# A change to a kernel

A Trainium2 kernel in raw Bass. Each change is traced through the code before it is run; then its result is given, and at the end why.

## The inputs

From the reference program:

~~~python
D_MODEL = 1024
BATCH = 1
SEQ = 256
DEPTH = 1
HEAD_DIM = 64
NSA_HEADS = 8
NSA_KV_GROUPS = 2
NSA_HPG = NSA_HEADS // NSA_KV_GROUPS
NSA_WIDTH = NSA_HEADS * HEAD_DIM
NSA_KV_WIDTH = NSA_KV_GROUPS * HEAD_DIM
CMP_LEN = 32
CMP_STRIDE = 16
CMP_HIDDEN = 2 * HEAD_DIM
SLC_BLOCK = 64
SLC_TOPN = 16
WINDOW = 512
MOBA_HEADS = 8
MOBA_WIDTH = MOBA_HEADS * HEAD_DIM
MOBA_BLOCK = 256
MOBA_TOPK = 3
TOTAL_HEADS = NSA_HEADS + MOBA_HEADS
Q_CHUNK = 32
RMS_EPS = 1e-6
COL_WIDTHS = (NSA_WIDTH, 6 * NSA_KV_WIDTH, 3 * NSA_HEADS, NSA_WIDTH, 3 * MOBA_WIDTH, MOBA_WIDTH, 2 * D_MODEL)
IN_COLS = NSA_WIDTH + 6 * NSA_KV_WIDTH + 3 * NSA_HEADS + NSA_WIDTH + 3 * MOBA_WIDTH + MOBA_WIDTH + 2 * D_MODEL
GRID_W = 64
CTX_LEN = 256
H_A = 8
KV_A = 2
G_A = H_A // KV_A
DH_A = 64
WINDOW_2 = 128
BLOCK = 128
BAND = BLOCK + 2 * WINDOW_2
H_B = 8
NOPE_B = 64
ROPE_B = 32
V_B = 64
Q_RANK = 384
KV_RANK = 256
MLA_SCALE = (NOPE_B + ROPE_B) ** -0.5
W_QA = H_A * DH_A
W_KA = KV_A * DH_A
def setup_inputs(seed=0):
    out = dict(first_inputs(seed))
    for name, value in second_inputs(seed + 1).items():
        if name != "x":
            out[name + "_2"] = value
    return out
def setup_inputs(seed=0):
    import zlib
    import numpy as np
    out = dict(_drawn_inputs(seed))
    spreads = {}
    factors = {'cmp_pe_k': 8.0,
     'ctx_2': 4.127,
     'b_mod_2': 8.0,
     'norm_attn_2': 8.0,
     'norm_ffn_2': 8.0,
     'sink_2': 8.0,
     'q_norm_2': 8.0,
     'kv_norm_2': 8.0,
     'w_q_up_2': 4.202}
    for name, (base, spread) in spreads.items():
        noise = np.random.default_rng([zlib.crc32(name.encode()), seed]).standard_normal(out[name].shape)
        drawn = base * np.exp(spread * noise) if base else spread * noise
        out[name] = __import__('jax').numpy.asarray(drawn.astype(out[name].dtype))
    for name, factor in factors.items():
        out[name] = (out[name] * factor).astype(out[name].dtype)
    return out
~~~

## The kernel

This version passes the check below. Parts that the changes do not touch are left out, as marked.

~~~python
from contextlib import ExitStack
import numpy as np
import concourse.bass as bass
from concourse import mybir
F32 = mybir.dt.float32
F32R = mybir.dt.float32r
ALU = mybir.AluOpType
ACT = mybir.ActivationFunctionType
AX_X = mybir.AxisListType.X
P = 128
S = 256
TOK = S // P
D = 1024
KC = D // P
# ... lines 15 to 17 left out
SLOT = 4096
SBUF_START = 16512
SBUF_END = 229344
N_CMP = 15
# ... lines 22 to 25 left out
KA, VA, CKV, CQ, KR = 512, 640, 768, 1024, 1408
# ... lines 27 to 31 left out
CAP = 32
EG = 4
NG = E // EG
STREAM = (["W0", "W1", "W2", "W3", "W4", "M0", "WC", "W5", "M1", "W6", "M2", "W7", "M3", "W8", "M4", "W9", "M5",
           "WA", "M6", "W10", "M7", "W11", "M8", "WB", "M9", "C0", "M10", "WO0", "M11", "WO1", "C1", "KU0",
           "X2", "X1", "X0", "QU", "KU1", "OUT0", "OUT1"]
# ... lines 38 to 63 stand in the diff
TAIL = ["ou00", "ou01", "ou10", "rT00", "rT01", "ou11", "rT10", "rT11", "lg1", "ls1", "afT", "slT", "gx0", "gx1"]
ROUTER = {"xT10": 2, "xT11": 3, "rT00": 2, "rT01": 3, "rT10": 4, "rT11": 5, "lg0": 6, "ls0": 7, "lg1": 6, "ls1": 7}
GROUPS = [name for name in DENSE + TAIL if name not in ROUTER]
BANK_OF = {name: n % 2 for n, name in enumerate(GROUPS)} | ROUTER
assert BANK_OF["gx0"] == 0 and BANK_OF["gx1"] == 1
ORDER = DENSE + ["lg0", "ls0"] + TAIL
USE_OF = {name: sum(BANK_OF[m] == BANK_OF[name] for m in ORDER[:n + 1]) for n, name in enumerate(ORDER)}
MOD_AFTER = {"qb1": 0, "cT": 1, "za0": 2, "za1": 3, "cO1": 4, "gA11": 5, "wa10": 6, "wa11": 7,
             "gB10": 8, "gB11": 9, "ck1": 10, "wb11": 11}
LAST_USE = {"W0": "qa1", "W1": "kvs", "W2": "va1", "W3": "qb1", "W4": "kb1", "W5": "vb1", "W6": "za1", "W7": "zb1",
            "W8": "gA10", "W9": "gA11", "W10": "gB10", "W11": "gB11", "WA": "wa11", "WB": "wb11", "WC": "cH",
            "C0": "ck1", "C1": "cc1", "KU0": "ckv11", "WO0": "wo10", "WO1": "wo11", "X2": "xa12", "X1": "xa11",
# ... lines 76 to 78 left out
ROUND_AFTER = {name: r for r, name in enumerate(
    ["qb0", "qb1", "kb0", "kb1", "vb0", "vb1", "za0", "za1", "zb0", "zb1", "gA00", "gA10", "gA01", "gA11"])}
def schedule():
    out = []
    for name in DENSE:
        for k in range(1, len(SPLIT)):
            if LAST_USE[SPLIT[k - 1]] == name and SPLIT[k] not in SPLIT_AFTER.values():
# ... lines 86 to 89 left out
        if name in SPLIT_AFTER:
            k = SPLIT.index(SPLIT_AFTER[name])
# ... lines 92 to 98 left out
        if name in MOD_AFTER:
            out.append(("mod", MOD_AFTER[name]))
# ... lines 101 to 118 left out
def build(nc, A, out):
    ctx = ExitStack()
    with ctx:
        def sem(name):
            return ctx.enter_context(nc.semaphore(name))
        placed = {}
        def sb(name, cols):
            start = max((a + 4 * n for a, n in placed.values()), default=SBUF_START)
            assert start + 4 * cols <= SBUF_END
            placed[name] = (start, cols)
            return nc.alloc_sbuf_tensor_at(name, [P, cols], F32, offset=start)
        def parts_at(name, where, start, cols):
            return nc.alloc_sbuf_tensor_at(name, [P, cols], F32R, offset=placed[where][0] + 4 * start)
        ring = sb("ring", 2 * SLOT)
        parts = sb("parts", 2 * SLOT)
        x_sb = sb("x_sb", TOK * D)
        tz = sb("tz", 4096)
        turned = tz[:, 0:2048]
        zz = tz[:, 2048:4096]
        rows = sb("rows", TOK * D)
        tabs = sb("tabs", 4096)
# ... lines 140 to 154 stand in the diff
            return v.rearrange(pattern, **sizes) if pattern else v
        def tiny(cols):
            a = used.get("small", 0)
# ... lines 158 to 160 left out
        def slot(name):
            b = BUFFER[STREAM.index(name)]
            if b < 2:
                return ring[:, b * SLOT:(b + 1) * SLOT]
            if b < 4:
                return parts[:, (b - 2) * SLOT:(b - 1) * SLOT]
            return {4: qk, 5: tabs, 6: mo, 7: vvc}[b][:, 0:SLOT]
# ... lines 168 to 178 stand in the diff
        weight_parts = parts_at("weight_parts", "parts", 0, 2 * SLOT)
        u_parts = parts_at("u_parts", "tz", 0, 2048)
        x_parts = parts_at("x_parts", "rows", 0, 2048)
        ml_parts = parts_at("ml_parts", "tabs", 2048, 2048)
        hl_parts = parts_at("hl_parts", "tz", 2048, 2048)
# ... lines 184 to 189 left out
        uT = turned[:, :].rearrange("p (c s) -> p c s", c=KC)
        uhigh, xlow, mlow, hlow = (t_[:, :].rearrange("p (c s) -> p c s", c=KC)
# ... lines 192 to 195 left out
        u32 = view(mo, 2048, 2048, "p (c s) -> p c s", c=KC)
# ... lines 197 to 232 left out
        hcT = zz[:, :].rearrange("p (c s) -> p c s", c=KC)
# ... lines 234 to 241 left out
        gG = view(vc, 3072, 1024)
        gF = view(vc, 4096, 1024)
# ... lines 244 to 251 left out
        wB = view(modr, 0, 1024, "p (t k) -> p t k", t=TOK)
        oT = zz[:, :].rearrange("p (c s) -> p c s", c=KC)
        soft_at = [view(modr, 1024, 512), view(pt, 1024, 512), view(sp, 0, 512), view(sp, 512, 512)]
        pT = [view(where, 0, 2048, "p (b i q) -> p b i q", b=2, i=4) for where in (mo, rows)]
        mod = modr[:, :].rearrange("p (r n) -> p r n", r=3)
# ... lines 257 to 264 stand in the diff
        hA = view(sp, 512, 512)
        hT = view(sp, 1024, 512)
        yE = view(pt, 0, 1024)
        gcol = tiny(KC)
        nat = tiny(KC)
        nff = tiny(KC)
        modc = tiny(96)
        mc = modc.rearrange("p (v q) -> p v q", v=2)
# ... lines 273 to 275 left out
        iota = tiny(CAP)
        wr = tiny(KC * 32).rearrange("p (c e) -> p c e", c=KC)
        fold = tiny(E)
        cc = tiny(2 * KC)
        ccE = tiny(2 * KC)
        csil = tiny(KC * 32).rearrange("p (c v) -> p c v", c=KC)
# ... lines 282 to 295 left out
        scl = tiny(4 * KC).rearrange("p (i c) -> p i c", i=4)
# ... lines 297 to 306 left out
        bank = [ctx.enter_context(nc.psum_tensor(f"bank{i}", [P, 512], F32)) for i in range(8)]
        DB = [bank[i] for i in (0, 1, 3, 4, 5, 6, 7, 2)]
        MB = bank[2]
        SB = bank[3:5]
        TB = bank[5:7]
        VB = bank[7]
        OB = (VB, MB)
        S4 = (bank[3], bank[4], bank[0], bank[1])
        def score_bank(u):
            s = u // 2
            return S4[(2 * (s - 1) if s else 0) % 4 + u % 2]
        slot_in = [sem(f"slot_in{i}") for i in range(BUFFERS)]
# ... lines 319 to 324 stand in the diff
        early_in = sem("early_in")
        gain_in = sem("gain_in")
        u_split = sem("u_split")
# ... lines 328 to 332 left out
        wmask_in = sem("wmask_in")
        bias_in = [sem(f"bias_in{i}") for i in range(2)]
        fin_in = sem("fin_in")
# ... lines 336 to 385 left out
        x2_ready = sem("x2_ready")
# ... lines 387 to 399 left out
        e_y2 = sem("e_y2")
# ... lines 401 to 405 left out
        def D_(name):
            return DB[BANK_OF[name]]
        def filled(eng, name):
            eng.wait_ge(d_ready[BANK_OF[name]], USE_OF[name])
        def kept(eng, name):
            eng.wait_ge(d_free[BANK_OF[name]], USE_OF[name])
# ... lines 412 to 427 left out
        def released(eng, name):
            if name in SPLIT:
                eng.wait_ge(split_v, 4 * SPLIT.index(name) + 4)
# ... lines 431 to 434 left out
            else:
                group, part = name[1:].split(".")
                eng.wait_ge(e_used, 12 * int(group) + 4 * "GUD".index(name[0]) + int(part) + 1)
# ... lines 438 to 443 left out
        def over(t, n):
            return t.rearrange("p (n k) -> p n k", n=1).to_broadcast([P, n, t.shape[1]])
# ... lines 446 to 460 left out
        def unit_turned(eng, u, copy):
# ... lines 462 to 465 left out
            return copy(pT[u // 4 % 2][:, b, :, q * P:(q + 1) * P],
# ... lines 467 to 473 left out
        def _(eng):
            stream = A["stream"]
            for t in range(TOK):
                eng.dma_start(xn[:, t, :], A["x"][t * P:(t + 1) * P, :]).then_inc(x_in[t], 16)
            for n, name in enumerate(STREAM):
                b = BUFFER[n]
                before = [k for k in range(n) if BUFFER[k] == b]
                if n >= N_DENSE and b == 4 and before[-1] < N_DENSE:
                    filled(eng, "kx2")
                    filled(eng, "kx3")
                elif before:
                    released(eng, STREAM[before[-1]])
                elif b == 4:
                    eng.wait_ge(scores, len(UNITS))
                elif b in (2, 3):
                    filled(eng, LAST_USE[SPLIT[-1]])
                elif b == 5:
# ... lines 491 to 503 stand in the diff
                        eng.dma_start(both[0][:, :, h], both[1][:, :, h]).then_inc((slot_in[b], last_in)[h], 16)
                if name == "W2":
                    eng.dma_start(tabs[:, 0:8 * CAUSAL], A["nsa_table"]).then_inc(nsa_table_in, 16)
                    eng.dma_start(tabs[:, 3072:3584], A["mod_bias"][:, 0:512]).then_inc(bias_in[0], 16)
                if name == "W9":
                    kept(eng, "cO1")
                    eng.dma_start(cn, A["ctx"].rearrange("(t p) d -> p t d", p=P)).then_inc(ctx_in, 16)
                    eng.dma_start(post, A["norm_post"].to_broadcast([P, D])).then_inc(post_in, 16)
                    eng.dma_start(gG, A["mod_bias"][:, 512:1536]).then_inc(bias_in[1], 16)
# ... lines 513 to 519 left out
        def _(eng):
# ... lines 521 to 526 left out
            eng.dma_start(ident[:, :], A["ident"]).then_inc(early_in, 16)
            eng.dma_start(gcol, A["norm_pre"]).then_inc(gain_in, 16)
            def copy(dst, src, name=None, scale=1.0):
                ins = act.activation(dst, src, ACT.Copy, scale=scale)
                if name:
                    leave(ins, name)
                return ins
            n_sq = [0]
            def sum_squares(src, k, junk):
                if n_sq[0]:
                    eng.wait_ge(squares, n_sq[0])
                act.activation(junk, src, ACT.Square, accum_out=ss[:, k:k + 1]).then_inc(squares, 1)
                n_sq[0] += 1
            for t in range(TOK):
                eng.wait_ge(x_in[t], 16)
                sum_squares(xn[:, t, :], t, pt[:, 0:D])
            def load_constants():
                for dst, name in constants:
                    eng.dma_start(dst, A[name]).then_inc(const_in, 16)
                eng.dma_start(sink, A["sink"].to_broadcast([P, 8])).then_inc(const_in, 16)
# ... lines 547 to 566 left out
            for kind, n in SCHEDULE:
                if kind == "split":
# ... lines 569 to 574 left out
                    copy(quarter(weight_parts, name, q), quarter(slot(name), name, q)).then_inc(split_a, 1)
# ... lines 576 to 587 left out
                elif kind == "turn":
# ... lines 589 to 592 left out
                    copy(ptn[:, u % 2, 0, :], TB[0][:, 0:CAUSAL]).then_inc(turned_a, 1)
                elif kind == "dense":
# ... lines 595 to 604 left out
                    elif name == "xT11":
                        for h in range(2):
                            kept(eng, f"xT0{h}")
                            kept(eng, f"xT1{h}")
                            copy(uhigh[:, 4 * h:4 * h + 4, :], u32[:, 4 * h:4 * h + 4, :]).then_inc(high_ready, 1)
# ... lines 610 to 618 left out
                    elif name in ("va0", "va1"):
                        filled(eng, name)
                        t = int(name[2])
                        copy(vv[:, S * t:S * t + S], D_(name)[:, 0:S])
# ... lines 623 to 626 left out
                    elif name == "kvs":
                        kept(eng, "kvc")
                        for g in range(2):
                            src = kvT[64 * g:64 * g + 64, :, :]
                            eng.dma_start(kv2[0:64, :, g, :], src).then_inc(kv2_in, 16)
                            eng.dma_start(kv2[64:128, :, g, 0:S - 1], src[:, :, 1:S]).then_inc(kv2_in, 16)
# ... lines 633 to 643 left out
                    elif name == "cH":
                        filled(eng, name)
                        copy(cW, D_(name)[:, 0:P], name)
# ... lines 647 to 652 left out
                    elif name == "cP":
                        filled(eng, name)
                        copy(cPT, D_(name)[:, :].rearrange("p (i q) -> p i q", i=4), name)
                    elif name[:3] in ("yaT", "ybT"):
                        filled(eng, name)
                        t = int(name[3])
                        copy((yaT if name[1] == "a" else ybT)[:, :, t * P:(t + 1) * P], D_(name)[:, :].rearrange("p (c s) -> p c s", c=4), None, 0.5)\
                            .then_inc(high_ready, 1)
                    elif name[:2] == "mT":
                        filled(eng, name)
                        t, h = int(name[2]), int(name[3])
                        copy(uhigh[:, 4 * h:4 * h + 4, t * P:(t + 1) * P],
                             D_(name)[:, :].rearrange("p (c s) -> p c s", c=4), None, 0.5).then_inc(high_ready, 1)
# ... lines 666 to 671 stand in the diff
                        copy(uhigh[:, 4:8, t * P:(t + 1) * P], hfull[:, 4:8, t * P:(t + 1) * P]).then_inc(high_ready, 1)
                    elif name in ("ck0", "ck1"):
                        filled(eng, name)
                        copy(pc[:, int(name[2]), 0:256], D_(name)[:, 0:256], name)
                    elif name in ("cc0", "cc1"):
                        filled(eng, name)
                        t = int(name[2])
                        copy(pc[:, t, 256:544], D_(name)[:, 0:288], name)
                        kept(eng, name)
                        sum_squares(pc[:, t, 256:512], 6 + t, pt[:, 0:256])
                    elif name[:2] == "wo":
                        filled(eng, name)
                        t, h = int(name[2]), int(name[3])
                        copy(rn[:, t, 512 * h:512 * h + 512], D_(name)[:, :], name)
                        if h == 1:
                            kept(eng, f"wo{t}0")
                            kept(eng, name)
                            sum_squares(rn[:, t, :], 4 + t, sp[:, 0:D])
# ... lines 690 to 702 stand in the diff
                        w = 512 if h < 2 else 416
                        copy(px[:, t, 512 * h:512 * h + w], D_(name)[:, 0:w], name)
                        if h == 1:
# ... lines 706 to 709 left out
                    elif name in ("qwT0", "qwT1"):
                        filled(eng, name)
                        t = int(name[3])
                        copy(qwT[:, :, t * P:(t + 1) * P], D_(name)[:, :].rearrange("p (j s) -> p j s", j=4), name,
                             HD ** -0.5)
                    elif name[:2] == "qu":
# ... lines 716 to 718 left out
                        copy(qcat[:, t, :, :].rearrange("p h d -> p (h d)")[:, 480 * h:480 * h + w], D_(name)[:, 0:w], name)
                    elif name[:3] in ("ckv", "xkv"):
# ... lines 721 to 723 left out
                        src = D_(name)[:, :].rearrange("p (h d) -> p h d", h=4)
                        copy(kcat[:, tk, 4 * h:4 * h + 4, 0:NOPE], src[:, :, 0:64])
                        leave(copy(vm[:, tk, 4 * h:4 * h + 4, :], src[:, :, 64:128]), name)
                        if name == "ckv11":
                            eng.wait_ge(x1_ready, 2)
                            sum_squares(xn[:, 1, :], 9, sp[:, 0:D])
                    elif name[:2] in ("qm", "kx", "kc") and int(name[2]) % 2 == 0:
                        filled(eng, name)
                        copy(mla_turned(name), D_(name)[0:QK, :].rearrange("p (h s) -> p h s", h=2), name)
            def finished(p):
                eng.wait_ge(u_pv, p + 1)
                copy(oT[:, p, :], OB[p % 2][:, 0:S]).then_inc(u_out, 1)
            for s in range(2, 17):
                if s == 2:
                    for u in range(2):
                        unit_turned(eng, u, copy).then_inc(u_turned_a, 1)
# ... lines 740 to 744 left out
                for u in (2 * s - 2, 2 * s - 1):
                    if not vector_turns(u):
                        unit_turned(eng, u, copy).then_inc(u_turned_a, 1)
# ... lines 748 to 754 stand in the diff
                eng.wait_ge(logit_max, t + 1)
                leave(act.activation(aff[:, t, :], D_(f"ls{t}")[:, 0:E], ACT.Exp, bias=rst[:, t:t + 1],
                                     accum_out=rst[:, 2 + t:3 + t]), f"ls{t}")
            for name in TAIL:
                if name[:2] == "ou":
                    t, h = int(name[2]), int(name[3])
                    if name == "ou11":
                        soft(0)
                    eng.wait_ge(x2_ready, 2 * t + h + 1)
# ... lines 764 to 771 stand in the diff
                    filled(eng, name)
                    leave(chosen(D_(name), 0), name)
            for g in range(NG):
                experts_done(eng, "G", g)
                if g:
                    eng.wait_ge(e_h, g)
                act.activation(hE, bank[0][:, :], ACT.Tanh, scale=0.5).then_inc(e_tanh, 1)
                if g == 0:
                    eng.wait_ge(side_turn, 1)
                    copy(ohT[:, 0:2, :], bank[2][:, :].rearrange("p (g s) -> p g s", g=2)).then_inc(side_a, 1)
                if g < NG - 1:
                    eng.wait_ge(side_turn, g + 2)
# ... lines 784 to 789 stand in the diff
        @block.gpsimd
        def _(eng):
            pool = nc.gpsimd
# ... lines 793 to 800 left out
            for n, (k, w) in enumerate([(0, 1), (1, 1), (2, 2), (6, 2), (4, 1), (8, 1), (5, 1), (9, 1), (10, 2), (12, 2),
# ... lines 802 to 808 left out
                pool.tensor_tensor(rs[:, k:k + w], ss[:, k:k + w], half[:, 2:3].to_broadcast([P, w]), ALU.pow)\
                    .then_inc(roots, 1)
                if n == 1:
                    eng.wait_ge(blocks_ready, 2)
                    pool.memset(view(vc, 512, 512), 0.0).then_inc(zeroed, 1)
                    both = [t_.rearrange("p (a b) -> p a b", a=4) for t_ in (tabs[:, 0:8 * CAUSAL], A["moba_table"])]
# ... lines 815 to 817 left out
                if n == 3:
# ... lines 819 to 821 left out
                    for j in range(4):
                        pool.memset(pick[32 * j:32 * j + 1, j, :], 1.0).then_inc(picked, 1)
                        eng.wait_ge(picked, j + 1)
        @block.tensor
        def _(eng):
            pe_ = nc.tensor
# ... lines 828 to 831 left out
            def turn(dst, src, n=P, m=P):
                return pe_.transpose(dst, src, ident[0:n, 0:n])
            def turn_tiles(name, src, cols=P):
# ... lines 835 to 869 left out
            def done(ins, name):
                ins.then_inc(d_ready[BANK_OF[name]], 1)
# ... lines 872 to 884 left out
            def dense(name):
# ... lines 886 to 978 left out
                elif name[:4] == "modT":
                    r = int(name[4])
                    eng.wait_ge(mod_kept, r + 1)
                    turn_tiles(name, mod[:, r, :])
# ... lines 983 to 986 left out
                elif name in ("ck0", "ck1", "cc0", "cc1"):
# ... lines 988 to 994 left out
                    w = weights("C0" if name[1] == "k" else "C1", KC, width)
                    done(rows_product(name, w, 0, width, t, hcT), name)
                elif name == "clT":
# ... lines 998 to 1002 left out
                    done(ins, name)
                elif name[:3] in ("ckv", "xkv"):
# ... lines 1005 to 1013 left out
                    done(rows_product(name, weights(sl, 2, D), 512 * h, 512, t, lcT if name[0] == "c" else lkT, 0, 2),
                         name)
                elif name[:2] == "wo":
                    t, h = int(name[2]), int(name[3])
                    if h == 0:
                        for i in range(2):
# ... lines 1020 to 1031 stand in the diff
                    turn_tiles(name, rn[:, t, 512 * h:512 * h + 512])
                elif name[:2] == "xa":
                    t, h = int(name[2]), int(name[3])
# ... lines 1035 to 1038 left out
                    done(split_rows(name, sl, t, hlow, t == 1, WIDTH.get(sl, 512)), name)
# ... lines 1040 to 1043 left out
                elif name == "kwT":
                    begin(name)
                    for i in range(4):
                        src = pc[:, i, 0:P] if i < 2 else px[:, i - 2, KA:KA + P]
                        ins = turn(D_(name)[:, i * P:(i + 1) * P], src)
                    done(ins, name)
                elif name[:2] in ("lq", "lk"):
# ... lines 1051 to 1056 left out
                    done(ins, name)
                elif name[:2] == "qu":
# ... lines 1059 to 1065 left out
                    done(rows_product(name, weights("QU", 3, 768), 480 * h, width, t, lqT, 0, 3), name)
                elif name[:2] in ("qm", "kx", "kc"):
# ... lines 1068 to 1073 left out
                    if name == "kc0":
                        kept(eng, "ckv10")
                        kept(eng, "ckv11")
                        eng.wait_ge(cat_ready, 1)
                    src, t0 = {"qm": (qcat, 0), "kx": (kcat, TOK), "kc": (kcat, 0)}[name[:2]]
# ... lines 1079 to 1229 left out
            def tail(name):
# ... lines 1231 to 1263 left out
                elif name in ("gx0", "gx1"):
                    eng.wait_ge(oh_ready, 1)
                    begin(name)
                    done(gather(D_(name), 0, int(name[2])), name)
            def gather(o, g, half):
                for i in range(4):
                    c = 4 * half + i
                    for t in range(TOK):
                        ins = pe_.matmul(o[:, i * P:(i + 1) * P], rn[:, t, c * P:(c + 1) * P], oh[:, t, g * P:(g + 1) * P],
                                         start=(t == 0), stop=(t == TOK - 1))
                return ins
            def first_output(h, first, last):
# ... lines 1276 to 1280 left out
                w = weights(f"OUT{h}", KC, 512)
                for c in range(first, last):
                    eng.wait_ge(u_out, c + 1)
                    ins = pe_.matmul(D_(name)[:, :], oT[:, c, 0:P], w[:, c, :], start=(c == 0), stop=(c == KC - 1))
                if last == KC:
                    done(ins, name)
# ... lines 1287 to 1304 left out
            first_output(0, 6, KC)
            first_output(1, 6, KC)
            for name in TAIL:
                tail(name)
            for g in range(NG):
                for m, b in (("G", 0), ("U", 1)):
                    if g == 0 and m == "G":
# ... lines 1312 to 1317 stand in the diff
                        arrived(eng, f"{m}{g}.{i}")
                        w = [expert_weights(f"{m}{g}.{i}", e).rearrange("p (k n) -> p k n", k=2) for e in range(EG)]
# ... lines 1320 to 1326 stand in the diff
                    eng.wait_ge(e_y, g)
                    eng.wait_ge(e_y2, g)
                if g == 0:
                    eng.wait_ge(oh_ready, 3)
                    for i in range(2):
                        for k in range(2):
                            for t in range(TOK):
                                a = (2 * i + k) * P
                                ins = turn(bank[2 + i][:, k * S + t * P:k * S + (t + 1) * P], ohv[:, t, a:a + P])
# ... lines 1336 to 1338 left out
                if g < NG - 1:
                    eng.wait_ge(oh_ready, 2)
                    for i in range(2):
                        ins = gather(bank[2 + i], g + 1, i)
                    ins.then_inc(side_turn, 1)
                eng.wait_ge(e_h, g + 1)
                for i in range(4):
                    ins = turn(bank[0][:, i * P:(i + 1) * P], hA[:, i * P:(i + 1) * P])
# ... lines 1347 to 1351 left out
                for i in range(4):
                    arrived(eng, f"D{g}.{i}")
                    w = [expert_weights(f"D{g}.{i}", e) for e in range(EG)]
                    for h in range(2):
                        if h == 1 and f"D{g}.{i}" == STREAM[-1]:
                            eng.wait_ge(last_in, 16)
                        for e in range(EG):
                            ins = pe_.matmul(bank[2 + h][32 * e:32 * e + 32, :], hT[:, i * P + 32 * e:i * P + 32 * e + 32],
                                             w[e][:, 512 * h:512 * h + 512], start=(i == 0), stop=(i == 3),
                                             tile_position=(0, 32 * e))
# ... lines 1362 to 1367 stand in the diff
                        for t in range(TOK):
                            pe_.matmul(bank[4 + 2 * t + h][:, :], ident[:, :], xn[:, t, 512 * h:512 * h + 512],
                                       start=True, stop=False)
                for h in range(2):
                    eng.wait_ge((e_y, e_y2)[h], g + 1)
                    for t in range(TOK):
                        ins = pe_.matmul(bank[4 + 2 * t + h][:, :], ohT[:, g, t * P:(t + 1) * P],
# ... lines 1375 to 1378 left out
        def _(eng):
# ... lines 1380 to 1391 left out
            def first_half(k, n_squares):
                eng.wait_ge(squares, n_squares)
                own(dve.tensor_scalar(ss[:, k:k + 1], ss[:, k:k + 1], 1.0 / D, EPS, ALU.mult, ALU.add))
            def half_root(k, k_first, n_squares):
                eng.wait_ge(squares, n_squares)
                dve.scalar_tensor_tensor(ss[:, k:k + 1], ss[:, k:k + 1], 1.0 / D, ss[:, k_first:k_first + 1],
# ... lines 1398 to 1411 left out
            def normalise(t, k, n_squares, dst=rn):
                mean_root(k + t, 1, D, n_squares)
# ... lines 1414 to 1464 left out
            def unit_mask(u):
# ... lines 1466 to 1473 left out
                for b in range(2):
                    h = j + 4 * b if kind != MOBA else 2 * j + b
                    for q in range(TOK):
                        w = P if q == 0 else S
                        src = SB[1 - q][:, b * w:(b + 1) * w]
# ... lines 1479 to 1510 left out
            def unit_max(u):
                _, _, q = unit_of(u)
                eng.wait_ge(u_scores, u + 1)
                if u == 0:
                    eng.wait_ge(wmask_in, 16)
# ... lines 1516 to 1545 left out
            for kind, n in SCHEDULE:
# ... lines 1547 to 1569 left out
                elif kind == "mod":
                    if n % 4 == 3:
                        eng.wait_ge(mod_used, n + 1)
                        eng.wait_ge(bias_in[min(n // 4, 1)], 16)
                        dve.tensor_tensor(mod[:, n // 4, :], MB[:, :], bias[n // 4], ALU.add).then_inc(mod_kept, 1)
# ... lines 1575 to 1590 left out
                elif kind == "dense":
# ... lines 1592 to 1620 left out
                    elif name == "va1":
# ... lines 1622 to 1626 left out
                        for i in range(2):
                            for a in range(2):
                                src = kv2[:, i, :, :].rearrange("p g (n l r) -> p g n l r", l=8, r=2)
                                src = src[:, :, a:a + N_CMP, :, 0].rearrange("p g n l -> p l g n")
# ... lines 1631 to 1638 left out
                    elif name in ("kb0", "kb1"):
                        filled(eng, name)
                        i = int(name[2])
                        src = D_(name)[:, :].rearrange("p (j s) -> p j s", j=2)
# ... lines 1643 to 1714 left out
                    elif name[:4] == "modT":
                        r = int(name[4])
                        filled(eng, name)
                        src = D_(name)[:, :].rearrange("p (b j v) -> p v j b", b=4, j=4)
# ... lines 1719 to 1748 left out
                    elif name[:2] == "hT":
                        t, h = int(name[2]), int(name[3])
                        c, q = slice(4 * h, 4 * h + 4), slice(t * P, (t + 1) * P)
                        if h == 0:
                            turned_mod(name, hfull, mc[:, 0, 0:8], scl[:, 0, :])
# ... lines 1754 to 1760 left out
                        if name == "hT01":
# ... lines 1762 to 1792 left out
                    unit_turned(eng, 2 * s - 1, dve.tensor_copy).then_inc(u_turned_v, 1)
                if s < 16:
                    unit_recip(2 * s + 1)
# ... lines 1796 to 1802 stand in the diff
                filled(eng, f"lg{t}")
                leave(dve.tensor_copy(partial[:, t, :], D_(f"lg{t}")[:, 0:P]), f"lg{t}")
            def softened(t):
# ... lines 1806 to 1811 left out
            own(dve.tensor_tensor(fold, ident[:, 0:E], ident[:, 32:32 + E], ALU.add))
            for i in range(2, 4):
                own(dve.tensor_tensor(fold, fold, ident[:, 32 * i:32 * i + E], ALU.add))
            for name in TAIL:
# ... lines 1816 to 1818 left out
                if name[:2] == "ou":
# ... lines 1820 to 1825 left out
                    leave(dve.tensor_tensor(r, D_(name)[:, :], gG[:, 512 * h:512 * h + 512], ALU.mult), name)
                    kept(eng, name)
                    dve.tensor_tensor(x, x, r, ALU.add).then_inc(x2_ready, 1)
# ... lines 1829 to 1834 left out
                elif name in ("rT00", "rT10"):
                    turned_mod(name, uT, mc[:, 0, 24:32], scl[:, 2, :])
                elif name == "lg1":
# ... lines 1838 to 1840 left out
                elif name == "afT":
# ... lines 1842 to 1846 left out
                    for i in range(CAP // 8):
# ... lines 1848 to 1854 left out
                elif name == "slT":
# ... lines 1856 to 1858 left out
                    for lo, n_ in ((0, EG), (EG, E - EG)):
                        for t in range(TOK):
                            ins = dve.tensor_tensor(oh[:, t, lo * CAP:(lo + n_) * CAP].rearrange("p (e s) -> p e s", e=n_),
                                                    bc(slt[:, t, lo:lo + n_], CAP), over(iota, n_), ALU.is_equal)
                        ins.then_inc(oh_ready, 1)
                elif name == "gx1":
# ... lines 1865 to 1867 left out
                    for t in range(TOK):
                        ins = dve.tensor_tensor(ohv[:, t, :].rearrange("p (e s) -> p e s", e=E),
                                                oh[:, t, :].rearrange("p (e s) -> p e s", e=E), bc(aff[:, t, :], CAP), ALU.mult)
                    ins.then_inc(oh_ready, 1)
            for g in range(NG):
                eng.wait_ge(e_tanh, g + 1)
                own(dve.scalar_tensor_tensor(hA, hE, 1.0, bank[0][:, :], ALU.add, ALU.mult))
                experts_done(eng, "U", g)
                dve.tensor_tensor(hA, hA, bank[1][:, :], ALU.mult).then_inc(e_h, 1)
                if g == 0:
                    eng.wait_ge(side_turn, 1)
                    dve.tensor_copy(ohT[:, 2:4, :], bank[3][:, :].rearrange("p (g s) -> p g s", g=2)).then_inc(side_v, 1)
# ... lines 1880 to 1885 stand in the diff
                dve.tensor_tensor(yE[:, 0:512], bank[2][:, :], gF[:, 0:512], ALU.mult).then_inc(e_y, 1)
                experts_done(eng, "D", g)
                dve.tensor_tensor(yE[:, 512:1024], bank[3][:, :], gF[:, 512:1024], ALU.mult).then_inc(e_y2, 1)
            def final_mean(t):
                eng.wait_ge(squares, 19 + t)
                dve.scalar_tensor_tensor(ss[:, 4 + t:5 + t], ss[:, 4 + t:5 + t], 1.0 / D, ss[:, t:t + 1],
                                         ALU.mult, ALU.add).then_inc(means, 1)
            def final_rows(t, h):
                cols = slice(512 * h, 512 * h + 512)
                dve.scalar_tensor_tensor(xn[:, t, cols], bank[4 + 2 * t + h][:, :], rs[:, 4 + t:5 + t], nfin[:, cols],
# ... lines 1896 to 1898 left out
            eng.wait_ge(fin_in, 16)
# ... lines 1900 to 1979 left out
        for m, src in (("G", "w_gate_2"), ("U", "w_up_2"), ("D", "w_down_2")):
# ... lines 1981 to 2017 left out
~~~

## The check

Each version is built for the chip and then run in the instruction-level simulator with its race detector on. The run must end, and the outputs must be finite and agree with the reference within bounds. A version can fail by a data race, a semaphore race, a deadlock, NaN or inf, wrong values, a read of memory that it has not written, or a refusal by the build. The simulator fills memory that was never written with NaN and refuses most reads of bytes that still belong to an earlier tile. The race detector takes semaphore waits and drains, with what follows from them, as order. Queue order serves between TensorE's matmuls and transposes, except in the row-tile case below; on another engine it does not order a compute instruction's write after an earlier compute instruction's read, whatever the distance. It also counts as data races, when nothing orders them, two engines on one PSUM bank and 32-partition quadrant, reads included; two matmuls from different row tiles of one tiling mode into one bank and quadrant; and two Pool instructions in which different Q7 cores both read or both write the same 16 partitions, the cores being counted from each operand's start partition. A wait on an engine's compute instruction covers its earlier compute instructions. Most reads of SBUF or PSUM bytes last written under another tensor's name are refused, padding included.

## Change 1, to the kernel above

~~~diff
--- before.py
+++ after.py
@@ -38,26 +38,27 @@
           + [f"{m}{g}.{i}" for g in range(NG) for m in ("G", "U", "D") for i in range(4)])
 N_DENSE = STREAM.index("G0.0")
 WARM = 14
-BUFFERS = 9
+BUFFERS = 10
 SECOND = STREAM.index("WA")
 LATE = {"KU0": 0, "X2": 1, "X1": 0, "X0": 1, "QU": 0, "KU1": 1, "OUT0": 2, "OUT1": 3}
 EXPERT_CYCLE = [0, 1, 4, 5, 6, 7, 2, 3, 8]
 def buffer_of(n):
     if n >= N_DENSE:
-        return EXPERT_CYCLE[(n - N_DENSE) % len(EXPERT_CYCLE)]
+        i = n - N_DENSE
+        return 9 if i == 9 else EXPERT_CYCLE[(i - (i > 9)) % len(EXPERT_CYCLE)]
     return n % 2 if n < SECOND else LATE.get(STREAM[n], (1, 4, 0)[(n - SECOND) % 3])
 BUFFER = [buffer_of(n) for n in range(len(STREAM))]
 TURN = [BUFFER[:n + 1].count(BUFFER[n]) for n in range(len(STREAM))]
 SPLIT = [n for n in STREAM if n in ("WA", "WB", "WO0", "WO1") or n != "W0" and n[0] in "WX" and n[1:].isdigit()]
 WIDTH = {"W2": 280, "X2": 416}
-SPLIT_AFTER = {"hT01": "X2", "modT2": "X2", "bF1": "X2", "hT10": "X2"}
+SPLIT_AFTER = {"hT01": "X2", "bG1": "X2", "modT2": "X2", "hT10": "X2"}
 DENSE = ["xT00", "xT01", "xT10", "xT11", "qa0", "qa1", "kvc", "kvs", "va0", "va1", "qb0", "qb1",
          "kb0", "cH", "kb1", "cT", "vb0", "cK", "vb1", "cS", "za0", "za1", "cP", "zb0", "zb1",
          "cO0", "cO1", "gA00", "gA10", "yaT0", "gA01", "yaT1", "gA11", "modT0", "wa00", "ybT0",
          "wa10", "ybT1", "wa01", "wa11", "gB00", "gB10", "cxT00", "cxT01", "cxT10", "cxT11",
          "gB01", "gB11", "wb00", "ck0", "wb10", "ck1", "wb01", "wb11", "mT00", "mT10", "mT01",
          "mT11", "modT1", "wo00", "cc0", "cc1", "wo10", "clT", "wo01", "wo11", "ckv00", "ckv01",
-         "ckv10", "hT00", "hT01", "ckv11", "bG0", "bG1", "modT2", "bF1", "bF0", "hT10", "hT11",
+         "ckv10", "hT00", "hT01", "ckv11", "bG0", "bG1", "modT2", "hT10", "hT11",
          "kc0", "kc1", "kc3", "xa02", "kc2", "xa12", "xa01", "xa11", "xa00", "lq0", "lq1",
          "xa10", "lk0", "lk1", "qu00", "qu01", "xkv00", "xkv01", "qwT0", "qu10", "qwT1", "kwT",
          "qu11", "xkv10", "xkv11", "qm0", "qm1", "qm2", "qm3", "kx0", "kx1", "kx2", "kx3"]
@@ -140,15 +141,16 @@
         mo = sb("mo", 4096)
         qk = sb("qk", 5120)
         vvc = sb("vvc", 6656)
+        modr = sb("modr", 1536)
         vv = vvc[:, 0:1536]
         vc = vvc[:, 1536:6656]
         sp = sb("sp", 1536)
         pt = sb("pt", 1536)
         lat = sb("lat", 2176)
         ident = sb("ident", P)
-        modr = sb("modr", 1536)
         rope = lat[:, 1792:2176]
         small = sb("small", 1400)
+        late_slot = nc.alloc_sbuf_tensor_at("late_slot", [P, 3072], F32, offset=placed["vvc"][0] + 4 * SLOT)
         used = {}
         def view(tensor, start, cols, pattern=None, **sizes):
             v = tensor[:, start:start + cols]
@@ -168,11 +170,14 @@
         def slot_pieces(name):
             if BUFFER[STREAM.index(name)] < 8:
                 return [slot(name)]
+            if BUFFER[STREAM.index(name)] == 9:
+                return [late_slot[:, :], tz[:, 1024:2048]]
             return [zz, lat[:, 0:SLOT // 2]]
         def expert_weights(name, e):
-            pieces = slot_pieces(name)
-            n = EG // len(pieces)
-            return pieces[e // n][:, e % n * 1024:e % n * 1024 + 1024]
+            for piece in slot_pieces(name):
+                if e < piece.shape[1] // 1024:
+                    return piece[:, 1024 * e:1024 * e + 1024]
+                e -= piece.shape[1] // 1024
         def arrived(eng, name):
             n = STREAM.index(name)
             eng.wait_ge(slot_in[BUFFER[n]], 16 * len(slot_pieces(name)) * TURN[n])
@@ -257,8 +262,8 @@
         bias = [view(tabs, 3072, 512), view(vc, 3072, 512), view(vc, 3584, 512)]
         pick = view(lat, 0, 512, "p (j q) -> p j q", j=4)
         nfin = gG
-        xs = view(tz, 0, 2048, "p (g c s) -> p g c s", g=2, c=KC)
-        oh = view(modr, 0, 1024, "p (t s) -> p t s", t=TOK)
+        xs = view(tz, 0, 1024, "p (c s) -> p c s", c=KC)
+        oh = view(modr, 512, 1024, "p (t s) -> p t s", t=TOK)
         ohv = view(pt, 0, 1024, "p (t s) -> p t s", t=TOK)
         ohT = view(qk, 4096, 1024, "p (g s) -> p g s", g=NG)
         hE = view(sp, 0, 512)
@@ -319,6 +324,9 @@
         last_in = sem("last_in")
         mod_used = sem("mod_used")
         e_used = sem("e_used")
+        gate_turn = sem("gate_turn")
+        gate_a = sem("gate_a")
+        gate_v = sem("gate_v")
         d_ready = [sem(f"d_ready{i}") for i in range(8)]
         d_free = [sem(f"d_free{i}") for i in range(8)]
         x_in = [sem(f"x_in{t}") for t in range(TOK)]
@@ -491,13 +499,17 @@
                     eng.wait_ge(u_scores, 32)
                 elif b == 8:
                     filled(eng, "ou11")
+                elif b == 9:
+                    eng.wait_ge(x2_ready, 2 * TOK)
                 elif b >= 6:
                     eng.wait_ge(u_pv, 8)
-                pieces = slot_pieces(name)
-                for i, piece in enumerate(pieces):
-                    w = SLOT // len(pieces)
+                at = 0
+                for piece in slot_pieces(name):
+                    i, at = at, at + piece.shape[1]
+                    if b == 9 and i:
+                        filled(eng, "lg1")
                     if name != STREAM[-1]:
-                        eng.dma_start(piece, stream[n, :, i * w:(i + 1) * w]).then_inc(slot_in[b], 16)
+                        eng.dma_start(piece, stream[n, :, i:at]).then_inc(slot_in[b], 16)
                 if name == STREAM[-1]:
                     both = [t_.rearrange("p (e h n) -> p e h n", e=EG, h=2) for t_ in (slot(name), stream[n, :, :])]
                     for h in range(2):
@@ -666,6 +678,10 @@
                     elif name in ("cxT01", "cxT11"):
                         turned_mod(name, hcT, mc[:, 1, 0:8], scl[:, 1, :])
                     elif name in ("hT01", "hT11"):
+                        if name == "hT11":
+                            kept(eng, "modT2")
+                            kept(eng, "bG1")
+                            eng.dma_start(modr[:, 0:1024], A["window_mask"]).then_inc(wmask_in, 16)
                         turned_mod(name, hfull, mc[:, 0, 0:8], scl[:, 0, :])
                         kept(eng, name)
                         t = int(name[2])
@@ -690,13 +706,10 @@
                             if t == 0:
                                 eng.wait_ge(x1_ready, 1)
                                 sum_squares(xn[:, 0, :], 8, sp[:, 0:D])
-                    elif name[:2] in ("bG", "bF"):
+                    elif name[:2] == "bG":
                         filled(eng, name)
                         h = int(name[2])
-                        copy((gG if name[1] == "G" else gF)[:, 512 * h:512 * h + 512], D_(name)[:, :], name)
-                        if name == "bF1":
-                            kept(eng, "modT2")
-                            eng.dma_start(modr[:, 0:1024], A["window_mask"]).then_inc(wmask_in, 16)
+                        copy(gG[:, 512 * h:512 * h + 512], D_(name)[:, :], name)
                     elif name[:2] == "xa":
                         filled(eng, name)
                         t, h = int(name[2]), int(name[3])
@@ -748,7 +761,7 @@
             finished(7)
             def chosen(src, g):
                 for c in range(4):
-                    ins = act.activation(xs[:, g % 2, c, :], src[:, c * P:(c + 1) * P], ACT.Identity,
+                    ins = act.activation(xs[:, c, :], src[:, c * P:(c + 1) * P], ACT.Identity,
                                          bias=mc[:, 0, 24 + c:25 + c], scale=scl[:, 2, c:c + 1])
                 return ins
             def soft(t):
@@ -764,8 +777,6 @@
                     sum_squares(xn[:, t, 512 * h:512 * h + 512], 14 + t if h else t, sp[:, 0:512])
                 elif name in ("rT01", "rT11"):
                     turned_mod(name, uT, mc[:, 0, 24:32], scl[:, 2, :])
-                    if name == "rT11":
-                        eng.dma_start(nfin, A["norm_final"].to_broadcast([P, D])).then_inc(fin_in, 16)
                 elif name == "ls1":
                     soft(1)
                 elif name == "gx0":
@@ -784,6 +795,10 @@
                     chosen(bank[2], g + 1).then_inc(side_a, 1)
                 eng.wait_ge(e_turn, g + 1)
                 copy(hT, bank[0][:, :], scale=0.5).then_inc(e_hT, 1)
+                if g == 0:
+                    eng.wait_ge(gate_turn, 1)
+                    copy(gF[:, 0:512], bank[0][:, :]).then_inc(gate_a, 1)
+                    eng.dma_start(nfin, A["norm_final"].to_broadcast([P, D])).then_inc(fin_in, 16)
             for n, (h, t) in enumerate((h, t) for h in range(2) for t in range(TOK)):
                 eng.wait_ge(e_out, NG + n)
                 sum_squares(bank[4 + 2 * t + h][:, :], 4 * h + t, sp[:, 0:512])
@@ -1020,12 +1035,11 @@
                             kept(eng, f"mT{t}{i}")
                     begin(name)
                     done(split_rows(name, f"WO{h}", t, mlow, t == 1), name)
-                elif name[:2] in ("bG", "bF"):
+                elif name[:2] == "bG":
                     h = int(name[2])
                     eng.wait_ge(picked, 4)
                     begin(name)
-                    r, j = (1, h) if name[1] == "G" else (2, 2 + h)
-                    done(pe_.matmul(D_(name)[:, :], pick[:, j, :], mod[:, r, :], start=True, stop=True), name)
+                    done(pe_.matmul(D_(name)[:, :], pick[:, h, :], mod[:, 1, :], start=True, stop=True), name)
                 elif name[:2] == "hT":
                     t, h = int(name[2]), int(name[3])
                     eng.wait_ge(normed, 5 + t)
@@ -1312,6 +1326,8 @@
                         kept(eng, "gx0")
                     if g:
                         eng.wait_ge(e_hT if b == 0 else e_h, g)
+                    if g == 1:
+                        eng.wait_ge((gate_a, gate_v)[b], 1)
                     for i in range(4):
                         if (g, m, i) == (0, "G", 2):
                             kept(eng, "gx1")
@@ -1320,7 +1336,7 @@
                         for k in range(2):
                             c = 2 * i + k
                             for e in range(EG):
-                                ins = pe_.matmul(bank[b][32 * e:32 * e + 32, :], xs[:, g % 2, c, e * CAP:(e + 1) * CAP], w[e][:, k, :],
+                                ins = pe_.matmul(bank[b][32 * e:32 * e + 32, :], xs[:, c, e * CAP:(e + 1) * CAP], w[e][:, k, :],
                                                  start=(c == 0), stop=(c == KC - 1), tile_position=(0, 32 * e))
                         ins.then_inc(e_used, 1)
                 if g:
@@ -1362,6 +1378,11 @@
                         if h == 0 and i == 3:
                             ins.then_inc(e_first, 1)
                     ins.then_inc(e_used, 1)
+                    if (g, i) == (0, 1):
+                        for c in range(KC):
+                            ins = pe_.matmul(bank[c // 4][:, c % 4 * P:c % 4 * P + P], mc[:, 0, 40 + c:41 + c].to_broadcast([P, P]),
+                                             ident[:, :], start=True, stop=True)
+                        ins.then_inc(gate_turn, 1)
                 if g == 0:
                     eng.wait_ge(x2_ready, 2 * TOK)
                     for h in range(2):
@@ -1796,7 +1817,7 @@
             def chosen(src, g):
                 for i in range(4):
                     c = 4 + i
-                    ins = dve.tensor_scalar(xs[:, g % 2, c, :], src[:, i * P:(i + 1) * P], scl[:, 2, c:c + 1],
+                    ins = dve.tensor_scalar(xs[:, c, :], src[:, i * P:(i + 1) * P], scl[:, 2, c:c + 1],
                                             mc[:, 0, 24 + c:25 + c], ALU.mult, ALU.add)
                 return ins
             def partial_logits(t):
@@ -1880,6 +1901,10 @@
                 if g < NG - 1:
                     eng.wait_ge(side_turn, g + 2)
                     chosen(bank[3], g + 1).then_inc(side_v, 1)
+                if g == 0:
+                    eng.wait_ge(gate_turn, 1)
+                    dve.tensor_copy(gF[:, 512:1024], bank[1][:, :]).then_inc(gate_v, 1)
+                    eng.wait_ge(gate_a, 1)
                 eng.wait_ge(e_first, g + 1)
                 if g:
                     eng.wait_ge(e_out, g)
~~~

### Trace

1. Inventory, in diff order.
- Buffers go from 9 to 10. Expert item i=9 (D0.1) gets buffer 9; later items shift by one in the cycle.
- `SPLIT_AFTER` swaps `bF1` for `bG1`; `DENSE` loses `bF1` and `bF0`.
- `modr` moves directly behind `vvc`; `late_slot` spans 3072 columns from `vvc` column 4096.
- `slot_pieces` and `expert_weights` handle unequal pieces (3072 + 1024 for buffer 9).
- `xs` shrinks to one group, tz 0..1024; `oh` moves to modr 512..1536.
- Semaphores `gate_turn`, `gate_a`, `gate_v` are new.
- SP waits `x2_ready` 4 and `lg1` for buffer 9.
- The window-mask DMA moves from `bF1` to `hT11`; the `nfin` DMA moves from `rT11` to the group-0 expert loop.
- `gF` is built by matmuls into banks 0 and 1 after D0.1, then copied by ACT (low half) and DVE (high half).

2. Buffer mapping. E is 512/CAP = 16, so NG = 4 and there are 48 expert items. Items 0..8 keep 0,1,4,5,6,7,2,3,8; i=9 gets 9; i=10 gets 0; i=47 gets `EXPERT_CYCLE[46 % 9]` = 1. The last item is therefore in the ring, one piece, so `slot(name)` is legal. Its predecessor in buffer 1 is i=38, G3.2, released at `e_used` 39. Buffer 9 has TURN 1; its two DMAs give 32 and `arrived` waits 16·2·1 = 32. The counts agree.

3. Dense order. Two names vanish together, so `n % 2` keeps its parity for `hT10` onward and the assertion on `gx0` holds. `hT01`, `bG1`, `modT2`, `hT10` follow DENSE order, giving four X2 quarters as before. The emitting lines are left out.

4. Window mask. The DMA overwrites modr 0..1024, that is mod rows 0 and 1. Could `bG1` still be reading row 1? ACT does `kept(eng, "bG1")` and `kept(eng, "modT2")` first, and PE issues bG0, modT0 and modT1 earlier. Both releases come from instructions ahead of `hT11`, so no cycle forms.

5. Late slot, addresses. It covers vvc 4096..6656 plus modr 0..512. `gG` is vvc 4608..5632 and `gF` is 5632..6656. `oh` starts at modr 512, just past it. The last read of `gG` is `leave(dve.tensor_tensor(r, ... gG ...))`, ahead of the `x2_ready` increment; SP waits for 4. Earlier DVE reads of the window mask are covered by that wait too. Views in vvc 4096..4608 stand in omitted lines.

6. Second piece, tz 1024..2048. These bytes held `uT`. SP waits `filled(eng, "lg1")`, the last printed router product name, and PE completes lg0 before it. `xs` occupies tz 0..1024 only, so ACT and DVE do not touch this piece.

7. Single `xs`. Does `chosen` for g+1 overwrite `xs` under the U matmuls of g? It waits `side_turn` g+2. For g=0, PE raises `side_turn` to 2 with the gather for group 1, issued after the U matmuls; a TensorE completion covers earlier ones, since the Trainium skill states that matmuls start and complete in program order. For g=2 the wait is 4, and for g=3 there is no gather. Closed.

8. `oh` now overlaps `soft_at[0]` (modr 1024..1536). The units finish before the `ou` products do, whose fill DVE has awaited before it writes `oh` in `slT`.

9. Values of the gate. `mc[:, 0, 40:48]` is r=2, j=2,3 under the printed `p v j b` reordering, with q = 16r+4j+b. The old `pick[:, 2+h]` took rows 64 and 96 of r=2, the same vector. A broadcast column against `ident` gives out[m,n] = mc[n] on every partition. Each matmul is a complete start/stop product on its own 128 columns, so clearing bits in the bank loses no sum.

10. Banks 0 and 1 at that moment. DVE has read both before `e_h` 1, which PE awaits before its transposes. ACT's read of bank 0 into `hT` precedes D0.0's use of `hT`; the exact wait is in lines left out. PE in g=1 waits `gate_a` before bank 0 and `gate_v` before bank 1. D0.2 and D0.3 use banks 2 and 3. No bank conflict is visible.

11. `gF` and `nfin` over `late_slot`. Both follow `wait_ge(gate_turn, 1)`, and the gate matmuls follow both halves of D0.1, so the weight reads are over. Both rewrite their bytes under `vvc`. The final reader waits `fin_in`.

12. Progress. ACT and DVE wait for `gate_turn` only after supplying `hT`, `side_a` and `side_v`. D0.1's DMA needs only tail work, and PE does not need `gate_a` until G1. No cycle.

13. DVE reads of `gF` in group 0. The order is: `dve.tensor_copy(gF[:, 512:1024], bank[1][:, :]).then_inc(gate_v, 1)`, wait `gate_a` 1, wait `e_first` 1, first product, `experts_done(eng, "D", g)`, second product reading `gF[:, 512:1024]`. The low half is closed by `gate_a`, since ACT wrote it. For the high half, which wait proves the copy finished? `gate_a` comes from ACT, which waited only `gate_turn`. `e_first` comes from D0.3, and PE passes `gate_v` only at U1, one group later. D0.2 and D0.3 are in buffers 0 and 1, released by G0.0 and G0.1, so their arrival says nothing. The body of `experts_done` is left out, but its D completion in group 0 precedes PE's only printed wait on `gate_v`.

14. Does VectorE's queue order the pair? The Trainium skill says that the per-op DRAIN is not a visibility fence and that a same-engine read after write needs a semaphore, though it also measures one intervening op as enough on silicon. The detector takes semaphore waits and drains as order, and grants queue order to TensorE. One product lies between copy and reader, but no DVE wait on `gate_v`. Elsewhere the kernel waits on itself, as in `own(dve.scalar_tensor_tensor(hA, ...))` and `kept(eng, name)` after `r`.

15. From group 1 onward PE's `gate_v` wait before U1 reaches DVE through `e_used`, so only the first group's second product is exposed.

16. Weighing. Slots, shapes, counts, gate values and bank hand-offs hold where printed. What stays open is the unordered write and read of `gF[:, 512:1024]` on VectorE in group 0. It is present on every schedule, and values would likely still be right. A data race is the forecast, with doubt over whether the detector flags that pair across an intervening instruction.

Verdict before the run: it fails with a data race (chance of passing: 45 in 100).

### Result

The version failed with a data race.

~~~text
RaceCondition: Single-core race (core 0)
READ(vvc_57) without proper synchronization with prior op WRITE(vvc_57) which is DVE instruction #677, but this READ is only synchronized with DVE instructions through #676.
Prior Instruction I-5309 : DVE TensorCopy wait:S[gate_turn]>=1 out=[dt.float32@vvc_57_set+6144:[[6656, 128], [1, 512]]] in=[dt.float32@bank1_set:[[512, 128], [1, 512]]]  update:S[gate_v]++1
Current Instruction I-5314 : DVE TensorTensor wait:S[e_used]>=12 out=[dt.float32@pt_60_set+512:[[1536, 128], [1, 512]]] in=[dt.float32@bank3_set:[[512, 128], [1, 512]], dt.float32@vvc_57_set+6144:[[6656, 128], [1, 512]]] op=AluOpType.mult  update:S[e_y2]++1
~~~

## Trying a fix

Steps 13 and 14 found this fault. Instruction #677 is the `tensor_copy` into `gF[:, 512:1024]` that raises `gate_v`; the current instruction is the group-0 product into `yE[:, 512:1024]`, whose `e_used` 12 wait reaches VectorE only through #676. A wait on `gate_v` must precede that product.

~~~diff
--- before.py
+++ after.py
@@ -1906,4 +1906,5 @@
                     dve.tensor_copy(gF[:, 512:1024], bank[1][:, :]).then_inc(gate_v, 1)
                     eng.wait_ge(gate_a, 1)
+                    eng.wait_ge(gate_v, 1)
                 eng.wait_ge(e_first, g + 1)
                 if g:
~~~

The new wait sits on VectorE behind the copy that raises `gate_v`, so both group-0 products start with the copy finished. The count is 1 and the semaphore has one increment, already issued, so no deadlock can come of it. The remaining risk is a second fault hidden behind this one: the late slot's bytes, the order of `nfin` against earlier accesses, or the single `xs`, parts of which rest on lines left out. Chance of passing: 80 in 100.

The patched version passed the check.

The run confirms that the added wait closes the reported race and that no second fault shows in this check; the patched version was not run on a chip. The patch cures the fault. It gives up only the freedom of the first group-0 product to start before the copy of the upper half completes. Directly before `dve.tensor_tensor(yE[:, 512:1024], ...)`, likewise for group 0, the wait would spare that product; that place was not tried.

## Why change 1 failed

The deciding rule, shown by the message, is that the race detector does not take VectorE issue order as ordering a write before a later read on the same engine; the trace gives the Trainium skill's statement to the same effect.

In the kernel before the change ACT wrote this half in the dense phase, and VectorE's later `eng.wait_ge(e_tanh, g + 1)` covers ACT's earlier work.

On a chip harm is unlikely, not run: the skill measured that one intervening VectorE op removes the stale read, and the first product intervenes.

The trace in hindsight. The forecast was right, and for the reported cause. Step 13 decided it by testing each wait against the copy; step 14 supplied the rule.

Step 6 is false in "the last printed router product name": `TAIL` and `ROUTER` also hold `ls1`, after `lg1`. Whether `ls1` reads `uT` is left out.

Step 13 is false in "which waited only `gate_turn`": ACT also waits `side_turn` and `e_turn`, among others. None follows from VectorE's copy, so the finding stands.

Steps 3, 5, 10 and 13 note left-out lines; the message's `e_used` wait confirms step 13's reading of `experts_done`. The message settles step 16's doubt: the pair is flagged across the intervening product. The patched version passed, so the change holds no other fault that the check sees.

To carry over. When a copy is moved onto the engine that later reads its result, check that between the copy and the read this engine waits on a semaphore that follows from the copy, or drains; another engine's semaphore that does not follow from the copy, or an instruction in between, does not order the pair for the race detector.
